# A change to a kernel

A Trainium2 kernel in Tile. Each change is traced through the code before it is run; then its result is given, and at the end why.

## The inputs

From the reference program:

~~~python
D_MODEL = 1024
BATCH = 1
SEQ = 1024
DEPTH = 2
HEAD_DIM = 64
D_MIX = D_MODEL
HA = (D_MIX // 2) // (2 * HEAD_DIM)
HB = (D_MIX // 4) // HEAD_DIM
HC = (D_MIX // 4) // HEAD_DIM
WA = HA * 2 * HEAD_DIM
WB = HB * HEAD_DIM
WC = HC * HEAD_DIM
ROT_DIM = HEAD_DIM // 4
ROPE_THETA = 500000.0
Q_BLOCK = 128
LN_EPS = 1e-5
SUBLN_EPS = 1e-5
DEEPNORM_ALPHA = (2 * DEPTH) ** 0.25
DEEPNORM_BETA = (8 * DEPTH) ** -0.25
SPLIT_SIZES = (WA, WA, WA, WA, WB, WB, WB, HB, WB, WC, WC, WC, WC)
VALUE_SEGMENTS = (2, 6, 11)
D_IN = sum(SPLIT_SIZES)
SPLIT_POINTS = tuple(int(v) for v in np.cumsum(SPLIT_SIZES)[:-1])
kernel_name = 'hybrid_diff_fox_stickbreak_heads'
_drawn_inputs = setup_inputs
def setup_inputs(seed: int = 0) -> dict:
    key = jax.random.key(seed)
    ks = jax.random.split(key, 13)
    x = jax.random.normal(ks[0], (BATCH, SEQ, D_MODEL), jnp.float32)
    ln_in_g = 1.0 + 0.02 * jax.random.normal(ks[1], (D_MODEL,), jnp.float32)
    ln_in_b = 0.02 * jax.random.normal(ks[2], (D_MODEL,), jnp.float32)
    col_scale = jnp.concatenate([
        jnp.full((n,), DEEPNORM_BETA if i in VALUE_SEGMENTS else 1.0, jnp.float32)
        for i, n in enumerate(SPLIT_SIZES)])
    w_in = (jax.random.normal(ks[3], (DEPTH, D_MODEL, D_IN), jnp.float32)
            * (D_MODEL ** -0.5) * col_scale)
    b_forget = 1.0 + 0.1 * jax.random.normal(ks[4], (DEPTH, HB), jnp.float32)
    lambda_q1 = 0.1 * jax.random.normal(ks[5], (DEPTH, HEAD_DIM), jnp.float32)
    lambda_k1 = 0.1 * jax.random.normal(ks[6], (DEPTH, HEAD_DIM), jnp.float32)
    lambda_q2 = 0.1 * jax.random.normal(ks[7], (DEPTH, HEAD_DIM), jnp.float32)
    lambda_k2 = 0.1 * jax.random.normal(ks[8], (DEPTH, HEAD_DIM), jnp.float32)
    subln_g = 1.0 + 0.02 * jax.random.normal(ks[9], (DEPTH, 2 * HEAD_DIM), jnp.float32)
    w_out = (jax.random.normal(ks[10], (DEPTH, D_MIX, D_MODEL), jnp.float32)
             * (D_MIX ** -0.5) * DEEPNORM_BETA)
    ln_g = 1.0 + 0.02 * jax.random.normal(ks[11], (DEPTH, D_MODEL), jnp.float32)
    ln_b = 0.02 * jax.random.normal(ks[12], (DEPTH, D_MODEL), jnp.float32)
    return {'x': x, 'ln_in_g': ln_in_g, 'ln_in_b': ln_in_b, 'w_in': w_in,
            'b_forget': b_forget, 'lambda_q1': lambda_q1, 'lambda_k1': lambda_k1,
            'lambda_q2': lambda_q2, 'lambda_k2': lambda_k2, 'subln_g': subln_g,
            'w_out': w_out, 'ln_g': ln_g, 'ln_b': ln_b}
def setup_inputs(seed=0):
    import zlib
    import numpy as np
    out = dict(_drawn_inputs(seed))
    spreads = {}
    factors = {'b_forget': 64.0,
     'lambda_q1': 5.308,
     'lambda_q2': 3.882,
     'lambda_k2': 5.603,
     'subln_g': 8.0}
    for name, (base, spread) in spreads.items():
        noise = np.random.default_rng([zlib.crc32(name.encode()), seed]).standard_normal(out[name].shape)
        drawn = base * np.exp(spread * noise) if base else spread * noise
        out[name] = __import__('jax').numpy.asarray(drawn.astype(out[name].dtype))
    for name, factor in factors.items():
        out[name] = (out[name] * factor).astype(out[name].dtype)
    return out
~~~

## The kernel

This version passes the check below.

~~~python
import math
from contextlib import ExitStack
import concourse.bass as bass
import concourse.tile as tile
from concourse import mybir
from concourse._compat import with_exitstack
F32 = mybir.dt.float32
F32R = mybir.dt.float32r
AF = mybir.ActivationFunctionType
ALU = mybir.AluOpType
PSUM = bass.MemoryType.PSUM
DRAM = bass.MemoryType.DRAM
P = 128
D = 1024
S = 1024
NB = S // P
NK = D // P
DEPTH = 2
HALF = 512
EPS = 1e-5
ALPHA = (2 * DEPTH) ** 0.25
QSCALE = 0.125
AQ, AK, AV, AG = 0, 512, 1024, 1536
BQ, BK, BV, BF, BG = 2048, 2304, 2560, 2816, 2820
CQ, CK, CV, CG = 3076, 3332, 3588, 3844
def f32(ap):
    return ap.bitcast(F32)
def row_pieces(n):
    cut = {640: 384, 768: 384, 896: 512, 1024: 512}.get(n, n)
    return [(0, cut)] + ([(cut, n)] if cut < n else [])
SCORE_US = [2 * sum(0.0945 if b - a == P else (b - a) / 2370 for a, b in row_pieces((i + 1) * P)) for i in range(NB)]
LAG = (0, 1, 2, 4)
@with_exitstack
def tile_trunk(ctx, tc, x, ln_in_g, ln_in_b, w_in, b_forget, lambda_q1, lambda_k1, lambda_q2,
               lambda_k2, subln_g, w_out, ln_g, ln_b, c_ident, c_mask, c_tri, c_rope, out):
    nc = tc.nc
    const = ctx.enter_context(tc.tile_pool(name="const", bufs=1))
    sb = ctx.enter_context(tc.tile_pool(name="sb", bufs=1))
    tiny = ctx.enter_context(tc.tile_pool(name="tiny", bufs=3))
    ps = ctx.enter_context(tc.tile_pool(name="ps", bufs=1, space=PSUM))
    dr = ctx.enter_context(tc.tile_pool(name="dr", bufs=1, space=DRAM))
    bufs = {"hT": 4, "K": 4, "Q1": 8, "Q2": 4, "e": 4, "wT": 2, "v": 2, "praw": 2, "y": 2, "gate": 1,
            "ou": 2, "wraw": 3, "whi": 5, "wlo": 5, "xy": 1, "yp": 1, "cs": 1}
    pbufs = {"acc": 2, "S": 4, "T": 2}
    def big(tag, name, shape=(P, S), dt=F32):
        return sb.tile(list(shape), dt, tag=tag, name=name, bufs=bufs[tag])
    def bank(tag, name, shape=(P, HALF)):
        return ps.tile(list(shape), F32, tag=tag, name=name, bufs=pbufs[tag])
    ident = const.tile([P, P], F32, name="ident")
    mask = const.tile([P, D + P], F32, name="mask")
    mhalf = const.tile([P, 4], F32, name="mhalf")
    h_dram = [dr.tile([S, D], F32, name=f"h_dram{l}") for l in range(DEPTH)]
    y_dram = [dr.tile([D, S], F32, name=f"y_dram{l}") for l in range(DEPTH)]
    c_dram = [dr.tile([NB * 4, P], F32, name=f"c_dram{l}") for l in range(DEPTH)]
    def load_gb(g_row, b_row, key):
        gt, bt = big("praw", f"lng_{key}"), big("praw", f"lnb_{key}")
        nc.sync.dma_start(gt, g_row.partition_broadcast(P))
        nc.sync.dma_start(bt, b_row.partition_broadcast(P))
        return gt, bt
    def norm_block(r, gt, bt, key, on_act=False):
        mv = tiny.tile([P, 2], F32, tag="mv", name=f"mv_{key}")
        if on_act:
            junk = big("Q1", f"junk_{key}", (P, HALF))
            sm = tiny.tile([P, 4], F32, tag="sm", name=f"sm_{key}")
            for a in range(2):
                nc.scalar.activation(junk, r[:, a * HALF:(a + 1) * HALF], AF.Copy, accum_out=sm[:, a:a + 1])
            nc.vector.tensor_scalar(mv[:, 0:1], sm[:, 0:1], sm[:, 1:2], 1.0 / D, ALU.add, ALU.mult)
            nc.vector.tensor_scalar(mv[:, 1:2], mv[:, 0:1], -1.0, None, ALU.mult)
            for a in range(2):
                nc.scalar.activation(junk, r[:, a * HALF:(a + 1) * HALF], AF.Square, bias=mv[:, 1:2],
                                     accum_out=sm[:, 2 + a:3 + a])
            nc.vector.tensor_tensor(mv[:, 1:2], sm[:, 2:3], sm[:, 3:4], ALU.add)
            nc.vector.tensor_scalar(mv[:, 1:2], mv[:, 1:2], 1.0 / D, None, ALU.mult)
        else:
            st = tiny.tile([P, 2, 6], F32, tag="st", name=f"st_{key}")
            for a in range(2):
                nc.vector.bn_stats(st[:, a, :], r[:, a * HALF:(a + 1) * HALF])
            nc.vector.bn_aggr(mv, st)
        rs = tiny.tile([P, 1], F32, tag="rs", name=f"rs_{key}")
        nc.gpsimd.tensor_scalar(rs, mv[:, 1:2], EPS, None, ALU.add)
        nc.gpsimd.tensor_tensor(rs, rs, mhalf[:, 0:1], ALU.pow)
        nc.vector.scalar_tensor_tensor(r, r, mv[:, 0:1], gt, ALU.subtract, ALU.mult)
        nc.vector.scalar_tensor_tensor(r, r, rs, bt, ALU.mult, ALU.add)
        return r
    def new_ht(key):
        return [[big("hT", f"hT_{key}_{a}_{b}", (P, NK, HALF), F32R) for b in range(2)] for a in range(2)]
    def spread(h, blk, hts, key):
        half, c = divmod(blk, 4)
        hi, lo = hts[half]
        cols = slice(c * P, (c + 1) * P)
        for n in range(2):
            t = bank("T", f"ht_ps_{key}_{n}")
            for k in range(4):
                m = (4 * n + k) * P
                nc.tensor.transpose(out=t[:, k * P:(k + 1) * P], in_=h[:, m:m + P], identity=ident)
            t3 = t.rearrange("p (k s) -> p k s", k=4)
            hs = hi[:, 4 * n:4 * n + 4, cols]
            nc.scalar.copy(hs, t3)
            nc.vector.tensor_tensor(lo[:, 4 * n:4 * n + 4, cols], t3, f32(hs), ALU.subtract)
    def split_w(raw, shape, key, lo_engine=None):
        hi, lo = big("whi", f"whi_{key}", shape, F32R), big("wlo", f"wlo_{key}", shape, F32R)
        nc.scalar.copy(hi, raw)
        (lo_engine or nc.gpsimd).tensor_tensor(lo, raw, f32(hi), ALU.subtract)
        return hi, lo
    def load_w(layer, col, n, key, lo_engine=None):
        kn = 4 if n == P else 2
        res = []
        for k in range(0, NK, kn):
            raw = big("wraw", f"wr_{key}_{k}", (P, kn, n))
            src = w_in[layer, k * P:(k + kn) * P, col:col + n].rearrange("(k p) c -> p k c", p=P)
            nc.sync.dma_start(raw, src)
            hi, lo = split_w(raw, (P, kn, n), f"{key}_{k}", lo_engine)
            res += [(hi[:, j, :], lo[:, j, :]) for j in range(kn)]
        return res
    def proj_cols(hts, w, evac, key):
        for half in range(2):
            hhi, hlo = hts[half]
            acc = bank("acc", f"acc_{key}_{half}")
            for k in range(NK):
                whi, wlo = w[k]
                nc.tensor.matmul(acc, lhsT=whi, rhs=hhi[:, k, :], start=k == 0, stop=False)
                nc.tensor.matmul(acc, lhsT=whi, rhs=hlo[:, k, :], start=False, stop=False)
                nc.tensor.matmul(acc, lhsT=wlo, rhs=hhi[:, k, :], start=False, stop=k == NK - 1)
                yield 0.65
            evac(half, acc)
    def proj_rows(hts, ws, n, evac, key):
        for blk in range(NB):
            hhi, hlo = hts[blk // 4]
            c = slice((blk % 4) * P, (blk % 4 + 1) * P)
            acc = bank("acc", f"acr_{key}_{blk}")
            for k in range(NK):
                whi, wlo = ws[k]
                nc.tensor.matmul(acc[:, :n], lhsT=hhi[:, k, c], rhs=whi, start=k == 0, stop=False)
                nc.tensor.matmul(acc[:, :n], lhsT=hhi[:, k, c], rhs=wlo, start=False, stop=False)
                nc.tensor.matmul(acc[:, :n], lhsT=hlo[:, k, c], rhs=whi, start=False, stop=k == NK - 1)
                yield 0.33
            evac(blk, acc)
    def split_rows(src, dst, cols, scale):
        for s in range(2):
            a, b = slice(64 * s, 64 * s + 64), slice(64 - 64 * s, 128 - 64 * s)
            hi = dst[s][a, cols]
            nc.scalar.activation(hi, src[a], AF.Copy, scale=scale)
            if scale == 1.0:
                nc.vector.tensor_tensor(dst[s][b, cols], src[a], f32(hi), ALU.subtract)
            else:
                nc.vector.scalar_tensor_tensor(dst[s][b, cols], src[a], scale, f32(hi), ALU.mult, ALU.subtract)
    def swapped(q1, key, halves):
        res = [[None, None], [None, None]]
        for half in halves:
            for s in range(2):
                q2 = big("Q2", f"Q2_{key}_{s}_{half}", (P, HALF), F32R)
                nc.sync.dma_start(f32(q2)[0:64], f32(q1[s][half])[64:128])
                nc.sync.dma_start(f32(q2)[64:128], f32(q1[s][half])[0:64])
                res[s][half] = q2
        return res
    def proj_gate(layer, hts, col, y, key):
        w = load_w(layer, col, P, f"g{key}")
        def evac(half, acc):
            cs = slice(half * HALF, (half + 1) * HALF)
            g = big("gate", f"gate_{key}_{half}", (P, HALF))
            nc.scalar.activation(g, acc, AF.Silu)
            nc.vector.tensor_tensor(y[:, cs], y[:, cs], g, ALU.mult)
        yield from proj_cols(hts, w, evac, f"g{key}")
    def proj_v(layer, hts, col, n, key, fx=None, ws=None):
        v = big("v", f"v_{key}", (P, NB, 256))
        ws = ws or load_w(layer, col, n, f"v{key}")
        def evac(blk, acc):
            nc.vector.tensor_copy(v[:, blk, :], acc[:, :256])
            if fx is not None:
                x_t, bias = fx
                nc.vector.tensor_tensor(x_t[:, blk * 4:blk * 4 + 4], acc[:, 256:260], bias, ALU.add)
        yield from proj_rows(hts, ws, n, evac, f"v{key}")
        return v
    def proj_heads(layer, hts, col, is_q, key, rope=None):
        scale = QSCALE if is_q else 1.0
        res = [[None, None], [None, None]] if is_q else [None, None]
        raw = big("praw", f"praw_{key}") if rope is not None else None
        def dest(half):
            if is_q:
                for s in range(2):
                    res[s][half] = big("Q1", f"Q1_{key}_{s}_{half}", (P, HALF), F32R)
                return [res[s][half] for s in range(2)], slice(0, HALF)
            if half == 0:
                for s in range(2):
                    res[s] = big("K", f"K_{key}_{s}", (P, S), F32R)
            return res, slice(half * HALF, (half + 1) * HALF)
        def evac(half, acc):
            if rope is None:
                d, cs = dest(half)
                split_rows(acc, d, cs, scale)
                return
            hs = slice(half * HALF, (half + 1) * HALF)
            nc.scalar.activation(raw[:, hs], acc, AF.Copy, scale=scale)
            xy, yp = big("xy", f"xy_{key}_{half}", (64, HALF)), big("yp", f"yp_{key}_{half}", (32, HALF))
            for s in range(2):
                r0 = 64 * s
                nc.sync.dma_start(xy[16 * s:16 * s + 16], raw[r0:r0 + 16, hs])
                nc.sync.dma_start(xy[32 + 16 * s:32 + 16 * s + 8], raw[r0 + 8:r0 + 16, hs])
                nc.sync.dma_start(xy[32 + 16 * s + 8:32 + 16 * s + 16], raw[r0:r0 + 8, hs])
            nc.gpsimd.tensor_tensor(xy, xy, rope[:, hs], ALU.mult)
            nc.sync.dma_start(yp, xy[32:64])
            nc.gpsimd.tensor_tensor(xy[0:32], xy[0:32], yp, ALU.add)
            for s in range(2):
                nc.sync.dma_start(raw[64 * s:64 * s + 16, hs], xy[16 * s:16 * s + 16])
            d, cs = dest(half)
            split_rows(raw[:, hs], d, cs, 1.0)
        yield from proj_cols(hts, load_w(layer, col, P, key), evac, key)
        return res
    def scores(i, kst, q1, q2, key):
        half, rows = i // 4, slice((i % 4) * P, (i % 4 + 1) * P)
        res = []
        for a, b in row_pieces((i + 1) * P):
            sc = bank("S", f"S_{key}_{a}")
            nc.tensor.matmul(sc[:, :b - a], lhsT=q1[half][:, rows], rhs=kst[:, a:b], start=True, stop=False)
            nc.tensor.matmul(sc[:, :b - a], lhsT=q2[half][:, rows], rhs=kst[:, a:b], start=False, stop=True)
            res.append((a, b, sc[:, :b - a]))
        return res
    def neg_max(pieces, other, e, key):
        lowest = 3.0e38
        for a, b, sc in pieces:
            nm = tiny.tile([P, 1], F32, tag="nm", name=f"nm_{key}_{a}", bufs=6)
            nc.vector.tensor_tensor_reduce(e[:, a:b], sc, other[:, a:b], -1.0, lowest, ALU.add, ALU.min, nm)
            lowest = nm
        return lowest
    def transposed(w, i, key):
        n = (i + 1) * P
        wt = big("wT", f"wT_{key}")
        for a in range(0, n, HALF):
            m = min(HALF, n - a)
            t = bank("T", f"T_{key}_{a}")
            for c in range(0, m, P):
                nc.tensor.transpose(out=t[:, c:c + P], in_=w[:, a + c:a + c + P], identity=ident)
            if a == 0:
                nc.scalar.copy(wt[:, a:a + m], t[:, :m])
            else:
                nc.vector.tensor_copy(wt[:, a:a + m], t[:, :m])
        return wt
    def attn_a(layer, head, kst, q1, q2, v, vcol, y, nlam, sg):
        key = f"A{layer}{head}"
        z1 = tiny.tile([P, NB], F32, tag="z1", name=f"z1_{key}", bufs=2)
        ws, wts, ous = {}, {}, {}
        def soft(i):
            n = (i + 1) * P
            es = []
            for s in range(2):
                k2 = f"{key}_{i}_{s}"
                sc = scores(i, kst[s], q1[s], q2[s], k2)
                e = big("e", f"e_{k2}")
                nm = neg_max(sc, mask[:, D + P - n:], e, k2)
                z = z1[:, i:i + 1] if s == 0 else tiny.tile([P, 1], F32, tag="z2", name=f"z2_{k2}")
                nc.scalar.activation(e[:, :n], e[:, :n], AF.Exp, bias=nm, scale=-1.0, accum_out=z)
                es.append(e)
            c = tiny.tile([P, 1], F32, tag="c", name=f"c_{key}_{i}")
            nc.vector.reciprocal(c, z)
            nc.vector.scalar_tensor_tensor(c, c, nlam, z1[:, i:i + 1], ALU.mult, ALU.mult)
            nc.vector.scalar_tensor_tensor(es[0][:, :n], es[1][:, :n], c, es[0][:, :n], ALU.mult, ALU.add)
            ws[i] = es[0]
            return 2 * SCORE_US[i]
        def turn(i):
            wts[i] = transposed(ws.pop(i), i, f"{key}_{i}")
            return 0.11 * (i + 1)
        def mix(i):
            wt = wts.pop(i)
            o = bank("T", f"O_{key}_{i}")
            for j in range(i + 1):
                nc.tensor.matmul(o[:, :P], lhsT=wt[:, j * P:(j + 1) * P], rhs=v[:, j, vcol:vcol + P],
                                 start=j == 0, stop=j == i)
            if i % 4 == 0:
                ous[i // 4] = big("ou", f"ou_{key}_{i}", (P, 4, P))
            nc.vector.tensor_copy(ous[i // 4][:, i % 4, :], o[:, :P])
            return 0.22 * (i + 1)
        def close(i):
            if i % 4 != 3:
                return 0.0
            ou, cs = ous.pop(i // 4), slice(i - 3, i + 1)
            t = bank("T", f"To_{key}_{i}")
            ss = tiny.tile([P, 4], F32, tag="ss", name=f"ss_{key}_{i}", bufs=2)
            rs = tiny.tile([P, 4], F32, tag="rsa", name=f"rsa_{key}_{i}", bufs=2)
            for b in range(4):
                nc.scalar.activation(t[:, b * P:(b + 1) * P], ou[:, b, :], AF.Square, scale=P ** -0.5,
                                     accum_out=ss[:, b:b + 1])
            nc.vector.scalar_tensor_tensor(rs, z1[:, cs], EPS, z1[:, cs], ALU.mult, ALU.mult)
            nc.vector.tensor_tensor(rs, rs, ss, ALU.add)
            nc.gpsimd.tensor_tensor(rs, rs, mhalf, ALU.pow)
            for b in range(4):
                nc.vector.tensor_scalar(ou[:, b, :], ou[:, b, :], rs[:, b:b + 1], None, ALU.mult)
                nc.tensor.transpose(out=t[:, b * P:(b + 1) * P], in_=ou[:, b, :], identity=ident)
            nc.vector.tensor_scalar(y[:, (i - 3) * P:(i + 1) * P], t, sg, None, ALU.mult)
            return 0.44
        return [(i, soft, turn, mix, close) for i in range(NB)]
    def attn_pair(layer, kind, pair, kst, q1, q2, v, y, negc=None):
        key = f"{kind}{layer}{pair}"
        ws, wts = {}, {}
        def soft(i):
            n = (i + 1) * P
            for s in range(2):
                k2 = f"{key}_{i}_{s}"
                sc = scores(i, kst[s], q1[s], q2[s], k2)
                if kind == "B":
                    diag = negc[s][:, n - P:n]
                    nc.gpsimd.tensor_tensor(diag, diag, mask[:, D:], ALU.add)
                    w = big("e", f"e_{k2}")
                    nm = neg_max(sc, negc[s], w, k2)
                    z = tiny.tile([P, 1], F32, tag="z2", name=f"z2_{k2}")
                    nc.scalar.activation(w[:, :n], w[:, :n], AF.Exp, bias=nm, scale=-1.0, accum_out=z)
                    nc.vector.reciprocal(z, z)
                    nc.vector.tensor_scalar(w[:, :n], w[:, :n], z, None, ALU.mult)
                else:
                    f, w = big("e", f"f_{k2}"), big("e", f"s_{k2}")
                    for a, b, p in sc:
                        nc.scalar.activation(f[:, a:b], p, AF.Sigmoid, scale=-1.0)
                        nc.scalar.activation(w[:, a:b], p, AF.Sigmoid)
                    fr = f[:, :n][:, ::-1]
                    nc.vector.tensor_tensor_scan(fr, fr, mask[:, :n], 0.0, ALU.mult, ALU.max)
                    nc.gpsimd.memset(w[:, n - 1:n], 0.0)
                    nc.vector.tensor_tensor(w[:, :n - 1], w[:, :n - 1], f[:, 1:n], ALU.mult)
                ws[i, s] = w
            return 2 * SCORE_US[i]
        def turn(i):
            wts[i] = [transposed(ws.pop((i, s)), i, f"{key}_{i}_{s}") for s in range(2)]
            return 0.22 * (i + 1)
        def mix(i):
            wt = wts.pop(i)
            o = bank("T", f"O_{key}_{i}")
            for j in range(i + 1):
                for s in range(2):
                    vc = (2 * pair + s) * 64
                    nc.tensor.matmul(o[64 * s:64 * s + 64, :P], lhsT=v[:, j, vc:vc + 64],
                                     rhs=wt[s][:, j * P:(j + 1) * P], start=j == 0, stop=j == i)
            nc.vector.tensor_copy(y[:, i * P:(i + 1) * P], o[:, :P])
            return 0.24 * (i + 1)
        order = range(NB) if kind == "C" else range(NB - 1, -1, -1)
        return [(i, soft, turn, mix, None) for i in order]
    def layer_scalars(layer):
        lam_init = 0.8 - 0.6 * math.exp(-0.3 * layer)
        ex = []
        for n, (a, b) in enumerate(((lambda_q1, lambda_k1), (lambda_q2, lambda_k2))):
            lt = big("ou", f"lt_{layer}{n}", (P, 2, 64))
            nc.sync.dma_start(lt[:, 0, :], a[layer].partition_broadcast(P))
            nc.sync.dma_start(lt[:, 1, :], b[layer].partition_broadcast(P))
            d = tiny.tile([P, 1], F32, tag="ld", name=f"ld_{layer}{n}", bufs=2)
            nc.vector.tensor_tensor_reduce(lt[:, 0, :], lt[:, 0, :], lt[:, 1, :], 1.0, 0.0, ALU.mult, ALU.add, d)
            nc.scalar.activation(d, d, AF.Exp)
            ex.append(d)
        nlam = tiny.tile([P, 1], F32, tag="nlam", name=f"nlam_{layer}", bufs=2)
        nc.vector.scalar_tensor_tensor(nlam, ex[1], -lam_init, ex[0], ALU.add, ALU.subtract)
        sg = tiny.tile([P, 1], F32, tag="sg", name=f"sg_{layer}", bufs=2)
        nc.sync.dma_start(sg, subln_g[layer].unsqueeze(1))
        nc.vector.tensor_scalar(sg, sg, 1.0 - lam_init, None, ALU.mult)
        bias = tiny.tile([P, 4], F32, tag="bf", name=f"bf_{layer}", bufs=2)
        nc.sync.dma_start(bias, b_forget[layer].partition_broadcast(P))
        return nlam, sg, bias
    def forget(layer, xt):
        n = NB * 4
        def t(nm):
            return tiny.tile([P, n], F32, tag=f"fg{nm}", name=f"fg{nm}_{layer}", bufs=1)
        a, u, w, d = t("a"), t("u"), t("w"), t("d")
        tri = big("ou", f"tri_{layer}", (P, 2, P))
        nc.sync.dma_start(tri, c_tri)
        nc.vector.scalar_tensor_tensor(a, xt, -1.0, xt, ALU.mult, ALU.max)
        nc.scalar.activation(u, a, AF.Exp, scale=-1.0)
        nc.vector.tensor_scalar(w, u, 1.0, None, ALU.add)
        nc.vector.scalar_tensor_tensor(d, w, -1.0, u, ALU.add, ALU.subtract)
        nc.vector.reciprocal(a, w)
        nc.vector.tensor_tensor(d, d, a, ALU.mult)
        nc.scalar.activation(w, w, AF.Ln)
        nc.vector.tensor_tensor(w, w, d, ALU.subtract)
        nc.vector.scalar_tensor_tensor(xt, xt, 0.0, w, ALU.min, ALU.subtract)
        c = bank("T", f"cps_{layer}")
        nc.tensor.matmul(c[:, :n], lhsT=tri[:, 0, :], rhs=xt, start=True, stop=False)
        for b in range(1, NB):
            nc.tensor.matmul(c[:, 4 * b:n], lhsT=tri[:, 1, :], rhs=xt[:, :n - 4 * b], start=False, stop=b == NB - 1)
        nc.vector.tensor_scalar(u, c[:, :n], -1.0, None, ALU.mult)
        ct = bank("T", f"ctp_{layer}")
        nc.tensor.transpose(out=ct[:n, :P], in_=u, identity=ident)
        cs = big("ou", f"cs_{layer}", (n, P))
        nc.vector.tensor_copy(cs, ct[:n, :P])
        nc.sync.dma_start(c_dram[layer], cs)
        negc = []
        cv = c_dram[layer].rearrange("(b h) s -> h b s", h=4)
        pair = big("v", f"negc_{layer}", (P, 2, NB, P))
        for hh, m in enumerate((big("cs", f"negc_{layer}0", (P, NB, P)), big("praw", f"negc_{layer}1", (P, NB, P)),
                                pair[:, 0], pair[:, 1])):
            nc.sync.dma_start(m, cv[hh].partition_broadcast(P))
            negc.append(m.rearrange("p b s -> p (b s)"))
        return negc
    OUT_ORDER = (6, 7, 0, 1, 2, 3, 4, 5)
    def load_wout(layer):
        halves = []
        def take(tag):
            name = f"wo_{layer}_{len(halves)}"
            size = {"K": 2, "v": 4, "cs": 2}.get(tag, 1)
            t = big(tag, name, (P, size, HALF), F32R)
            halves.extend(t[:, m, :] for m in range(size))
        for tag, count in (("K", 2), ("Q1", 4), ("xy", 1), ("yp", 1), ("cs", 1), ("Q1", 4), ("Q2", 4), ("K", 2), ("v", 2)):
            for _ in range(count):
                take(tag)
        res = {}
        for n, e in enumerate(OUT_ORDER):
            his, los = halves[4 * n:4 * n + 2], halves[4 * n + 2:4 * n + 4]
            for a in range(2):
                raw = big("wraw", f"wor_{layer}_{e}_{a}", (P, HALF))
                nc.sync.dma_start(raw, w_out[layer, e * P:(e + 1) * P, a * HALF:(a + 1) * HALF])
                nc.scalar.copy(his[a], raw)
                nc.vector.tensor_tensor(los[a], raw, f32(his[a]), ALU.subtract)
            res[e] = list(zip(his, los))
        return res
    def out_block(layer, blk, wo, ylast, key):
        rows = slice(blk * P, (blk + 1) * P)
        yhi, ylo = big("e", f"yhi_{key}", (P, NK, P), F32R), big("e", f"ylo_{key}", (P, NK, P), F32R)
        for e0, en in ((0, 4), (4, 1), (6, 2)):
            raw = big("wraw", f"yr_{key}_{e0}", (P, en, P))
            nc.sync.dma_start(raw, y_dram[layer][e0 * P:(e0 + en) * P, rows].rearrange("(k p) s -> p k s", p=P))
            nc.scalar.copy(yhi[:, e0:e0 + en, :], raw)
            nc.gpsimd.tensor_tensor(ylo[:, e0:e0 + en, :], raw, f32(yhi[:, e0:e0 + en, :]), ALU.subtract)
        r = big("y", f"r_{key}")
        nc.sync.dma_start(r, h_dram[layer][rows, :])
        accs = [bank("S", f"aco_{key}_{a}") for a in range(2)]
        for a in range(2):
            cs = slice(a * HALF, (a + 1) * HALF)
            for n, e in enumerate(OUT_ORDER):
                whi, wlo = wo[e][a]
                if e == 5:
                    yh, yl = ylast[0][:, rows], ylast[1][:, rows]
                else:
                    yh, yl = yhi[:, e, :], ylo[:, e, :]
                nc.tensor.matmul(accs[a], lhsT=yh, rhs=whi, start=n == 0, stop=False)
                nc.tensor.matmul(accs[a], lhsT=yh, rhs=wlo, start=False, stop=False)
                nc.tensor.matmul(accs[a], lhsT=yl, rhs=whi, start=False, stop=n == NK - 1)
            nc.vector.scalar_tensor_tensor(r[:, cs], r[:, cs], ALPHA, accs[a], ALU.mult, ALU.add)
        return r
    nc.vector.memset(mhalf, -0.5)
    gt = bt = wv0 = None
    hts = new_ht("0")
    for blk in range(NB):
        r = big("e" if blk < 4 else "K", f"x_{blk}")
        nc.sync.dma_start(r, x[0, blk * P:(blk + 1) * P, :])
        if blk == 0:
            gt, bt = load_gb(ln_in_g, ln_in_b, "in")
            nc.sync.dma_start(ident, c_ident)
            wv0 = load_w(0, CV, 256, "vC00", nc.vector)
        norm_block(r, gt, bt, f"in{blk}", blk % 2 == 1)
        spread(r, blk, hts, f"in{blk}")
        nc.sync.dma_start(h_dram[0][blk * P:(blk + 1) * P, :], r)
    nc.sync.dma_start(mask, c_mask)
    COLS = {"q": {"C": CQ, "A": AQ, "B": BQ}, "k": {"C": CK, "A": AK, "B": BK}, "g": {"C": CG, "A": AG, "B": BG}}
    EBASE = {"A": 0, "B": 4, "C": 6}
    START = ("vC0", "qC0", "kC0")
    FOLLOW = {"C0": ("qC1", "kC1", "qA0"), "C1": ("kA0", "vA0", "gC0", "qA1"), "A0": ("kA1", "gC1", "vA2", "qA2"),
              "A1": ("kA2", "gA0", "qA3"), "A2": ("kA3", "gA1", "vB0"), "A3": ("qB0", "kB0", "gA2"),
              "B0": ("qB1", "kB1", "gA3"), "B1": ("gB0", "gB1")}
    for layer in range(DEPTH):
        got, vs, ys, extra = {}, {}, {}, {}
        def project(step):
            op, kind, n = step[0], step[1], int(step[2])
            u = step[1:]
            key = f"{op}{kind}{layer}{n}"
            if op in "qk":
                got[step] = yield from proj_heads(layer, hts, COLS[op][kind] + P * n, op == "q", key,
                                                  extra["rope"] if kind == "A" else None)
                if op == "q":
                    got["2" + u] = swapped(got[step], key, (1, 0) if kind == "B" else (0, 1))
            elif op == "v":
                col, width = {"C": (CV, 256), "A": (AV + P * n, 256), "B": (BV, 260)}[kind]
                fx = None
                if kind == "B":
                    xt = tiny.tile([P, NB * 4], F32, tag="fx", name=f"fx_{layer}", bufs=1)
                    fx = (xt, extra["bias"])
                vs[u] = vs[f"{kind}{n + 1}"] = yield from proj_v(
                    layer, hts, col, width, key, fx, wv0 if layer == 0 and kind == "C" else None)
                if kind == "B":
                    extra["negc"] = forget(layer, xt)
            else:
                y = ys.pop(u)
                yield from proj_gate(layer, hts, COLS["g"][kind] + P * n, y, key)
                if u != "B1":
                    e = EBASE[kind] + n
                    nc.sync.dma_start(y_dram[layer][e * P:(e + 1) * P, :], y)
                    return
                extra["ylast"] = yl = (big("wT", f"ylhi_{layer}", (P, S), F32R), big("wT", f"yllo_{layer}", (P, S), F32R))
                for a in range(2):
                    cs = slice(a * HALF, (a + 1) * HALF)
                    nc.scalar.copy(yl[0][:, cs], y[:, cs])
                    nc.vector.tensor_tensor(yl[1][:, cs], y[:, cs], f32(yl[0][:, cs]), ALU.subtract)
        for step in START:
            for _ in project(step):
                pass
        extra["rope"] = big("cs", f"rope_{layer}", (64, S))
        nc.sync.dma_start(extra["rope"], c_rope)
        nlam, sg, extra["bias"] = layer_scalars(layer)
        pipe, cursor, finished = [], 0, {}
        def advance():
            nonlocal cursor
            cost = 0.0
            for stage, lag in reversed(list(enumerate(LAG))):
                at = cursor - lag
                if 0 <= at < len(pipe):
                    u, blk = pipe[at]
                    if blk[1 + stage] is not None:
                        cost += blk[1 + stage](blk[0])
                    if stage == len(LAG) - 1:
                        finished[u] = finished.get(u, 0) + 1
            cursor += 1
            return cost
        for u, steps in FOLLOW.items():
            kind, m = u[0], int(u[1])
            key = f"{kind}{layer}{m}"
            q1, kst, q2 = got.pop("q" + u), got.pop("k" + u), got.pop("2" + u)
            y = ys[u] = big("y", f"y_{key}")
            if kind == "A":
                blocks = attn_a(layer, m, kst, q1, q2, vs[u], (m % 2) * P, y, nlam, sg)
            else:
                blocks = attn_pair(layer, kind, m, kst, q1, q2, vs[u], y,
                                   extra["negc"][2 * m:2 * m + 2] if kind == "B" else None)
            pipe += [(u, blk) for blk in blocks]
            fill_all = sum({"v": 21.0}.get(st[0], 10.4) for st in steps)
            attn_all = 2 * sum(SCORE_US) + (0.33 if kind == "A" else 0.46) * 36
            filled = attended = 0.0
            for step in steps:
                if step[0] == "g":
                    while finished.get(step[1:], 0) < NB:
                        attended += advance()
                for cost in project(step):
                    filled += cost
                    while cursor < len(pipe) and attended / attn_all < filled / fill_all:
                        attended += advance()
            while cursor < len(pipe):
                advance()
        ylast = extra["ylast"]
        gt, bt = load_gb(ln_g[layer], ln_b[layer], f"l{layer}")
        wo = load_wout(layer)
        last = layer == DEPTH - 1
        nxt = None if last else new_ht(str(layer + 1))
        for blk in range(NB):
            key = f"o{layer}{blk}"
            r = out_block(layer, blk, wo, ylast, key)
            norm_block(r, gt, bt, key)
            rows = slice(blk * P, (blk + 1) * P)
            if last:
                nc.sync.dma_start(out[0, rows, :], r)
            else:
                spread(r, blk, nxt, key)
                nc.sync.dma_start(h_dram[layer + 1][rows, :], r)
        hts = nxt
_INS = ["x", "ln_in_g", "ln_in_b", "w_in", "b_forget", "lambda_q1", "lambda_k1", "lambda_q2",
        "lambda_k2", "subln_g", "w_out", "ln_g", "ln_b"]
def _constants():
    import numpy as np
    ident = np.eye(P, dtype=np.float32)
    qi, ki = np.arange(P)[:, None], np.arange(P)[None, :]
    inv = np.float32(500000.0) ** (-np.arange(0, 16, 2, dtype=np.float32) / np.float32(16))
    ang = (np.arange(S, dtype=np.float32)[:, None] * inv[None, :].astype(np.float32)).astype(np.float32)
    cos, sin = np.cos(ang).T.astype(np.float32), np.sin(ang).T.astype(np.float32)
    return {
        "c_ident": ident,
        "c_mask": np.concatenate([ident[:, ::-1], np.zeros((P, D - P), np.float32),
                                  np.where(ki <= qi, 0.0, -1e30).astype(np.float32)], axis=1),
        "c_tri": np.stack([(qi <= ki).astype(np.float32), np.ones((P, P), np.float32)], axis=1),
        "c_rope": np.concatenate([np.tile(np.concatenate([cos, cos]), (2, 1)),
                                  np.tile(np.concatenate([-sin, sin]), (2, 1))]),
    }
def kernel(**inputs):
    import numpy as np
    import concourse.bacc as bacc
    from concourse.bass_utils import run_bass_kernel_spmd
    nc = bacc.Bacc("TRN2", target_bir_lowering=False, num_devices=1)
    arrays, args = {}, []
    for name, a in [(n, inputs[n]) for n in _INS] + list(_constants().items()):
        a = np.ascontiguousarray(a)
        arrays[f"in_{name}_dram"] = a
        args.append(nc.dram_tensor(f"in_{name}_dram", a.shape, mybir.dt.from_np(a.dtype), kind="ExternalInput").ap())
    args.append(nc.dram_tensor("out_dram", (1, S, D), F32, kind="ExternalOutput").ap())
    with tile.TileContext(nc) as tc:
        tile_trunk(tc, *args)
    r = run_bass_kernel_spmd(nc, [arrays], core_ids=[0])
    return r.results[0]["out_dram"]
~~~

## The check

Each version is built for the chip and then run in the instruction-level simulator with its race detector on. The run must end, and the outputs must be finite and agree with the reference within bounds. A version can fail by a data race, a semaphore race, a deadlock, NaN or inf, wrong values, a read of memory that it has not written, or a refusal by the build. The simulator fills memory that was never written with NaN and refuses most reads of bytes that still belong to an earlier tile. Tile gives a tile its slot at its first write; tiles of one tag take their slots in the order in which the code first writes them, while other ready work may be reordered; a deadlock over slots is found when the kernel is built. The race detector takes semaphore waits and drains, with what follows from them, as order. Queue order serves between TensorE's matmuls and transposes, except in the row-tile case below; on another engine it does not order a compute instruction's write after an earlier compute instruction's read, whatever the distance. It also counts as data races, when nothing orders them, two engines on one PSUM bank and 32-partition quadrant, reads included; two matmuls from different row tiles of one tiling mode into one bank and quadrant; and two Pool instructions in which different Q7 cores both read or both write the same 16 partitions, the cores being counted from each operand's start partition. A wait on an engine's compute instruction covers its earlier compute instructions. Most reads of SBUF or PSUM bytes last written under another tensor's name are refused, padding included.

## Change 1, to the kernel above

~~~diff
--- before.py
+++ after.py
@@ -29,7 +29,8 @@
     cut = {640: 384, 768: 384, 896: 512, 1024: 512}.get(n, n)
     return [(0, cut)] + ([(cut, n)] if cut < n else [])
 SCORE_US = [2 * sum(0.0945 if b - a == P else (b - a) / 2370 for a, b in row_pieces((i + 1) * P)) for i in range(NB)]
-LAG = (0, 1, 2, 4)
+LAG = (0, 1, 2, 3, 5)
+PARTNER = list(range(8, 16)) + list(range(8)) + list(range(16, 32))
 @with_exitstack
 def tile_trunk(ctx, tc, x, ln_in_g, ln_in_b, w_in, b_forget, lambda_q1, lambda_k1, lambda_q2,
                lambda_k2, subln_g, w_out, ln_g, ln_b, c_ident, c_mask, c_tri, c_rope, out):
@@ -40,7 +41,7 @@
     ps = ctx.enter_context(tc.tile_pool(name="ps", bufs=1, space=PSUM))
     dr = ctx.enter_context(tc.tile_pool(name="dr", bufs=1, space=DRAM))
     bufs = {"hT": 4, "K": 4, "Q1": 8, "Q2": 4, "e": 4, "wT": 2, "v": 2, "praw": 2, "y": 2, "gate": 1,
-            "ou": 2, "wraw": 3, "whi": 5, "wlo": 5, "xy": 1, "yp": 1, "cs": 1}
+            "ou": 2, "wraw": 3, "whi": 5, "wlo": 5, "xy": 1, "cos": 1, "sin": 1}
     pbufs = {"acc": 2, "S": 4, "T": 2}
     def big(tag, name, shape=(P, S), dt=F32):
         return sb.tile(list(shape), dt, tag=tag, name=name, bufs=bufs[tag])
@@ -53,7 +54,7 @@
     y_dram = [dr.tile([D, S], F32, name=f"y_dram{l}") for l in range(DEPTH)]
     c_dram = [dr.tile([NB * 4, P], F32, name=f"c_dram{l}") for l in range(DEPTH)]
     def load_gb(g_row, b_row, key):
-        gt, bt = big("praw", f"lng_{key}"), big("praw", f"lnb_{key}")
+        gt, bt = big("cos", f"lng_{key}"), big("sin", f"lnb_{key}")
         nc.sync.dma_start(gt, g_row.partition_broadcast(P))
         nc.sync.dma_start(bt, b_row.partition_broadcast(P))
         return gt, bt
@@ -165,16 +166,15 @@
         v = big("v", f"v_{key}", (P, NB, 256))
         ws = ws or load_w(layer, col, n, f"v{key}")
         def evac(blk, acc):
-            nc.vector.tensor_copy(v[:, blk, :], acc[:, :256])
+            nc.scalar.copy(v[:, blk, :], acc[:, :256])
             if fx is not None:
                 x_t, bias = fx
                 nc.vector.tensor_tensor(x_t[:, blk * 4:blk * 4 + 4], acc[:, 256:260], bias, ALU.add)
         yield from proj_rows(hts, ws, n, evac, f"v{key}")
         return v
-    def proj_heads(layer, hts, col, is_q, key, rope=None):
+    def proj_heads(layer, hts, col, is_q, key, rope, done):
         scale = QSCALE if is_q else 1.0
         res = [[None, None], [None, None]] if is_q else [None, None]
-        raw = big("praw", f"praw_{key}") if rope is not None else None
         def dest(half):
             if is_q:
                 for s in range(2):
@@ -185,27 +185,20 @@
                     res[s] = big("K", f"K_{key}_{s}", (P, S), F32R)
             return res, slice(half * HALF, (half + 1) * HALF)
         def evac(half, acc):
-            if rope is None:
-                d, cs = dest(half)
-                split_rows(acc, d, cs, scale)
-                return
-            hs = slice(half * HALF, (half + 1) * HALF)
-            nc.scalar.activation(raw[:, hs], acc, AF.Copy, scale=scale)
-            xy, yp = big("xy", f"xy_{key}_{half}", (64, HALF)), big("yp", f"yp_{key}_{half}", (32, HALF))
-            for s in range(2):
-                r0 = 64 * s
-                nc.sync.dma_start(xy[16 * s:16 * s + 16], raw[r0:r0 + 16, hs])
-                nc.sync.dma_start(xy[32 + 16 * s:32 + 16 * s + 8], raw[r0 + 8:r0 + 16, hs])
-                nc.sync.dma_start(xy[32 + 16 * s + 8:32 + 16 * s + 16], raw[r0:r0 + 8, hs])
-            nc.gpsimd.tensor_tensor(xy, xy, rope[:, hs], ALU.mult)
-            nc.sync.dma_start(yp, xy[32:64])
-            nc.gpsimd.tensor_tensor(xy[0:32], xy[0:32], yp, ALU.add)
-            for s in range(2):
-                nc.sync.dma_start(raw[64 * s:64 * s + 16, hs], xy[16 * s:16 * s + 16])
+            src = acc
+            if rope is not None:
+                hs = slice(half * HALF, (half + 1) * HALF)
+                src = big("praw", f"praw_{key}_{half}", (P, HALF))
+                other = big("xy", f"xy_{key}_{half}", (P, HALF))
+                nc.vector.stream_shuffle(other, acc, PARTNER)
+                nc.vector.tensor_tensor(src, acc, rope[0][:, hs], ALU.mult)
+                nc.gpsimd.tensor_tensor(other, other, rope[1][:, hs], ALU.mult)
+                nc.gpsimd.tensor_tensor(src, src, other, ALU.add)
             d, cs = dest(half)
-            split_rows(raw[:, hs], d, cs, 1.0)
+            split_rows(src, d, cs, scale)
+            if half == 1:
+                done(res)
         yield from proj_cols(hts, load_w(layer, col, P, key), evac, key)
-        return res
     def scores(i, kst, q1, q2, key):
         half, rows = i // 4, slice((i % 4) * P, (i % 4 + 1) * P)
         res = []
@@ -272,8 +265,8 @@
         def close(i):
             if i % 4 != 3:
                 return 0.0
-            ou, cs = ous.pop(i // 4), slice(i - 3, i + 1)
-            t = bank("T", f"To_{key}_{i}")
+            ou, cs = ous[i // 4], slice(i - 3, i + 1)
+            t = bank("T", f"sq_{key}_{i}")
             ss = tiny.tile([P, 4], F32, tag="ss", name=f"ss_{key}_{i}", bufs=2)
             rs = tiny.tile([P, 4], F32, tag="rsa", name=f"rsa_{key}_{i}", bufs=2)
             for b in range(4):
@@ -284,10 +277,17 @@
             nc.gpsimd.tensor_tensor(rs, rs, mhalf, ALU.pow)
             for b in range(4):
                 nc.vector.tensor_scalar(ou[:, b, :], ou[:, b, :], rs[:, b:b + 1], None, ALU.mult)
+            return 0.0
+        def emit(i):
+            if i % 4 != 3:
+                return 0.0
+            ou = ous.pop(i // 4)
+            t = bank("T", f"To_{key}_{i}")
+            for b in range(4):
                 nc.tensor.transpose(out=t[:, b * P:(b + 1) * P], in_=ou[:, b, :], identity=ident)
             nc.vector.tensor_scalar(y[:, (i - 3) * P:(i + 1) * P], t, sg, None, ALU.mult)
             return 0.44
-        return [(i, soft, turn, mix, close) for i in range(NB)]
+        return [(i, soft, turn, mix, close, emit) for i in range(NB)]
     def attn_pair(layer, kind, pair, kst, q1, q2, v, y, negc=None):
         key = f"{kind}{layer}{pair}"
         ws, wts = {}, {}
@@ -330,7 +330,7 @@
             nc.vector.tensor_copy(y[:, i * P:(i + 1) * P], o[:, :P])
             return 0.24 * (i + 1)
         order = range(NB) if kind == "C" else range(NB - 1, -1, -1)
-        return [(i, soft, turn, mix, None) for i in order]
+        return [(i, soft, turn, mix, None, None) for i in order]
     def layer_scalars(layer):
         lam_init = 0.8 - 0.6 * math.exp(-0.3 * layer)
         ex = []
@@ -379,7 +379,7 @@
         negc = []
         cv = c_dram[layer].rearrange("(b h) s -> h b s", h=4)
         pair = big("v", f"negc_{layer}", (P, 2, NB, P))
-        for hh, m in enumerate((big("cs", f"negc_{layer}0", (P, NB, P)), big("praw", f"negc_{layer}1", (P, NB, P)),
+        for hh, m in enumerate((big("cos", f"negc_{layer}0", (P, NB, P)), big("sin", f"negc_{layer}1", (P, NB, P)),
                                 pair[:, 0], pair[:, 1])):
             nc.sync.dma_start(m, cv[hh].partition_broadcast(P))
             negc.append(m.rearrange("p b s -> p (b s)"))
@@ -389,10 +389,10 @@
         halves = []
         def take(tag):
             name = f"wo_{layer}_{len(halves)}"
-            size = {"K": 2, "v": 4, "cs": 2}.get(tag, 1)
+            size = {"K": 2, "v": 4}.get(tag, 1)
             t = big(tag, name, (P, size, HALF), F32R)
             halves.extend(t[:, m, :] for m in range(size))
-        for tag, count in (("K", 2), ("Q1", 4), ("xy", 1), ("yp", 1), ("cs", 1), ("Q1", 4), ("Q2", 4), ("K", 2), ("v", 2)):
+        for tag, count in (("K", 2), ("Q1", 4), ("praw", 2), ("xy", 1), ("ou", 1), ("Q1", 4), ("Q2", 4), ("K", 2), ("v", 2)):
             for _ in range(count):
                 take(tag)
         res = {}
@@ -446,8 +446,8 @@
     COLS = {"q": {"C": CQ, "A": AQ, "B": BQ}, "k": {"C": CK, "A": AK, "B": BK}, "g": {"C": CG, "A": AG, "B": BG}}
     EBASE = {"A": 0, "B": 4, "C": 6}
     START = ("vC0", "qC0", "kC0")
-    FOLLOW = {"C0": ("qC1", "kC1", "qA0"), "C1": ("kA0", "vA0", "gC0", "qA1"), "A0": ("kA1", "gC1", "vA2", "qA2"),
-              "A1": ("kA2", "gA0", "qA3"), "A2": ("kA3", "gA1", "vB0"), "A3": ("qB0", "kB0", "gA2"),
+    FOLLOW = {"C0": ("qC1", "kC1", "vA0"), "C1": ("qA0", "kA0", "gC0"), "A0": ("qA1", "kA1", "gC1", "vA2"),
+              "A1": ("qA2", "kA2", "gA0"), "A2": ("qA3", "kA3", "gA1", "vB0"), "A3": ("qB0", "kB0", "gA2"),
               "B0": ("qB1", "kB1", "gA3"), "B1": ("gB0", "gB1")}
     for layer in range(DEPTH):
         got, vs, ys, extra = {}, {}, {}, {}
@@ -456,10 +456,12 @@
             u = step[1:]
             key = f"{op}{kind}{layer}{n}"
             if op in "qk":
-                got[step] = yield from proj_heads(layer, hts, COLS[op][kind] + P * n, op == "q", key,
-                                                  extra["rope"] if kind == "A" else None)
-                if op == "q":
-                    got["2" + u] = swapped(got[step], key, (1, 0) if kind == "B" else (0, 1))
+                def done(res):
+                    got[step] = res
+                    if op == "q":
+                        got["2" + u] = swapped(res, key, (1, 0) if kind == "B" else (0, 1))
+                yield from proj_heads(layer, hts, COLS[op][kind] + P * n, op == "q", key,
+                                      extra["rope"] if kind == "A" else None, done)
             elif op == "v":
                 col, width = {"C": (CV, 256), "A": (AV + P * n, 256), "B": (BV, 260)}[kind]
                 fx = None
@@ -485,8 +487,11 @@
         for step in START:
             for _ in project(step):
                 pass
-        extra["rope"] = big("cs", f"rope_{layer}", (64, S))
-        nc.sync.dma_start(extra["rope"], c_rope)
+        extra["rope"] = []
+        for n, tag in enumerate(("cos", "sin")):
+            t = big(tag, f"{tag}_{layer}")
+            nc.sync.dma_start(t, c_rope[n])
+            extra["rope"].append(t)
         nlam, sg, extra["bias"] = layer_scalars(layer)
         pipe, cursor, finished = [], 0, {}
         def advance():
@@ -556,8 +561,8 @@
         "c_mask": np.concatenate([ident[:, ::-1], np.zeros((P, D - P), np.float32),
                                   np.where(ki <= qi, 0.0, -1e30).astype(np.float32)], axis=1),
         "c_tri": np.stack([(qi <= ki).astype(np.float32), np.ones((P, P), np.float32)], axis=1),
-        "c_rope": np.concatenate([np.tile(np.concatenate([cos, cos]), (2, 1)),
-                                  np.tile(np.concatenate([-sin, sin]), (2, 1))]),
+        "c_rope": np.stack([np.concatenate([cos, cos, np.ones((48, S), np.float32)] * 2),
+                            np.concatenate([-sin, sin, np.zeros((48, S), np.float32)] * 2)]),
     }
 def kernel(**inputs):
     import numpy as np
~~~

### Trace

1. Hunks in order.
- `LAG` becomes five stages (0,1,2,3,5); `PARTNER` is a 32-entry list.
- `bufs`: `yp` and `cs` go, `cos` and `sin` (1 each) come.
- `load_gb` moves from `praw` to `cos`/`sin`.
- `proj_v` copies v by ScalarE.
- `proj_heads`: `stream_shuffle`, one VectorE multiply, two Pool operations replace the DMAs; `praw` and `xy` are (P, HALF); results go through `done`.
- `close` is cut into `close` (bank `sq`) and `emit` (bank `To`); `attn_pair` gets an extra None.
- `forget`: negc goes into `cos` and `sin`.
- `load_wout`: tags `praw` 2, `xy` 1, `ou` 1 replace `xy`, `yp`, `cs`.
- `FOLLOW` is reordered; `project` defines `done`; rope is two tiles; `c_rope` is (2,128,S).

2. Rope arithmetic. Do the rows match? `c_rope[0]` has cos(8), cos(8), ones(48), twice: 128 rows. `PARTNER` exchanges 0..7 with 8..15 in each 32-partition quadrant. Row 0 gives x0·cos − x8·sin, and row 8 gives x8·cos + x0·sin, as before. Quadrants 1 and 3 are also exchanged, but there sin is 0 and cos is 1, so `src` keeps acc. The scale 0.125 now comes after, through `split_rows(src, d, cs, scale)`; a power of two changes nothing. Values hold.

3. Operands. `stream_shuffle(other, acc, PARTNER)` reads one PSUM tensor and writes SBUF on VectorE. `tensor_tensor(src, acc, rope[0][:, hs], ...)` has one PSUM input. The Pool operations touch only `other`, `src` and rope, all in SBUF and all from partition 0, so each Q7 core keeps its own 16 partitions. In `split_rows` the two SBUF inputs `src[a]` and `hi` both start at 64·s, in one quadrant. Legal as far as the printed lines show.

4. `proj_v`: ScalarE reads `acc[:, :256]`, VectorE reads columns 256:260 of the same bank. The Trainium skill's PSUM page counts even two reads as a collision, but Tile serialises a same-bank pair of two engines inside one tensor. No race here.

5. `done`. Is a later step's name captured? Each `project` call has its own `step`, `op`, `u`, `key`, and `done(res)` runs in evac of half 1, after both halves are set. `got` is filled before the next unit pops it.

6. `load_wout` count: K 4 + Q1 4 + praw 2 + xy 1 + ou 1 + Q1 4 + Q2 4 + K 4 + v 8 = 32, as 8·4 needs. The `ou` slot is 4·128·4 = 2 KiB, which equals (P,1,HALF). Space: `cs` 4, `yp` 2, `praw` 8 become `cos` 4, `sin` 4, `praw` 4, so it shrinks by 2 KiB.

7. `cos`/`sin` order: ln_in rows, rope, negc, ln rows. negc is written in `forget`, after qA3 and kA3, which are the last rope readers; ln rows come after B's last reads in code order. No cycle on these.

8. `v` (2 slots): vC0, vA0, then vA2 after gC1, which waits until C1 is finished; vB0 after gA1, which waits for A1. Those releases are earlier in the code. The pair in `forget` takes vA2's slot once A3 is over; its only readers are B1's blocks, so A3 does not depend on it.

9. `ou` (2 slots) under the new lags. `mix(i)` at i%4==0 makes `ous[i//4]`. Take A2: `pipe` entries 32..39, `cursor` 32 at its start because each unit ends with `while cursor < len(pipe): advance()`.
- `mix(0)` (entry 32) at cursor 34: `ous[0]`.
- `close(3)` (entry 35) at cursor 38.
- `mix(4)` (entry 36) at cursor 38: `ous[1]`.
- `emit(3)` at cursor 35+5 = 40, `emit(7)` at 44.
Within attention alone, the next `mix(0)` is at 42, after `emit(3)`, so two slots do. Does anything else ask for `ou` while both are held? `forget` does: `tri = big("ou", ...)` and `cs = big("ou", ...)`.

10. Where is the cursor when `forget` is traced? It runs after the last yield of `vB0`, the last step of A2: ("qA3", "kA3", "gA1", "vB0"). `fill_all` = 3·10.4 + 21 = 52.2. `filled` at the last yield = 48·0.65 + 64·0.33 = 31.2 + 21.12 = 52.32, a ratio above 1.
The eight advances at cursors 32..39 cost 2·sum(SCORE_US) + 0.33·36 plus two emits of A1 (entry 27 at cursor 32, entry 31 at 36), which is attn_all + 0.88.
The last of them, at cursor 39, costs soft(7) = 4·1024/2370 ≈ 1.73, turn(6) = 0.77, mix(5) = 1.32: about 3.8. So before it `attended` is about attn_all − 2.9, below the ratio, and the loop makes it. `gA1` forces only up to cursor 37. Hence cursor = 40 when the generator resumes into `forget`. Advance 40 is not yet traced.

11. So at `forget` both `ous[0]` and `ous[1]` of A2 hold the slots, and the last readers of `ous[0]`, the transposes of `emit(3)`, are traced later, in A3. In the earlier code `close` with lag 4 did this at cursor 39, before `forget`.

12. Could Tile simply run `emit(3)` ahead of `tri`? It may reorder ready work, but `emit(3)` writes `bank("T", To_...)`, and T's tiles are first written in code order. `forget` traces `c = bank("T", f"cps_{layer}")` earlier than that `To`. The first write of `cps` is `nc.tensor.matmul(c[:, :n], lhsT=tri[:, 0, :], ...)`, which needs the tri DMA, which needs an `ou` slot. The ring:
- tri's DMA waits for the release of `ous[0]` (or `ous[1]`);
- that release waits for the transposes into `To_A02_3` (for `ous[1]`, `To_A02_7`);
- that `To` waits its turn in T behind `cps_0`;
- `cps_0` waits for tri.
Every link is on one of two tags with two slots each, and no schedule removes one. A free second T slot is no help, since the turn is by order of first write.

13. Remaining places: `sq` is written by Square and never read, only its accumulators are; `emit` writes `To` fully before the y write reads it. `PARTNER` has 32 entries. Nothing there comes earlier than step 12.

14. Weighing: the rope rewrite holds, and the split of `close` leaves two `ou` tiles open at the moment `forget` asks for a third, while their release stands behind `forget` in tag `T`. This is certain in layer 0 and would be found when the kernel is built. The forecast is a deadlock over slots.

Verdict before the run: it deadlocks (chance of passing: 4 in 100).

### Result

The version deadlocked.

~~~text
DeadlockException: Deadlock detected!
Tile tri_0_4477 (needed by I-4478, InstDMACopy from kernel.py::359) is waiting for a slot of tag 'ou' of pool 'sb' (bufs=2); all of that tag's slots are held by ou_A02_0_3854, ou_A02_4_4215.
Tile e_A03_2_1_4687 (needed by I-4689, InstCustomDveAnt from kernel.py::215) is waiting for a slot of tag 'e' of pool 'sb' (bufs=4); all of that tag's slots are held by e_A02_7_0_4373, e_A03_0_0_4559, e_A03_1_0_4613, e_A03_2_0_4680.
Tile S_A03_4_0_384_4798 (needed by I-4799, InstMatmult from kernel.py::207) is waiting for a slot of tag 'S' of pool 'ps' (bufs=4); all of that tag's slots are held by S_A03_2_1_0_4684, S_A03_3_0_0_4746, S_A03_3_1_0_4753, S_A03_4_0_0_4795.
Tile Q2_qB00_0_0_4714 (needed by I-4715, InstDMACopy from kernel.py::153) is waiting for a slot of tag 'Q2' of pool 'sb' (bufs=4); all of that tag's slots are held by Q2_qA03_0_1_3798, Q2_qA03_1_1_3801, Q2_qB00_0_1_4708, Q2_qB00_1_1_4711.
Tile gate_gA02_1_5089 (needed by I-5090, InstActivation from kernel.py::162) is waiting for a slot of tag 'gate' of pool 'sb' (bufs=1); all of that tag's slots are held by gate_gA02_0_5012.
Tile acc_kB01_0_5320 (needed by I-5321, InstMatmult from kernel.py::122) is waiting for a slot of tag 'acc' of pool 'ps' (bufs=2); all of that tag's slots are held by acc_ggA02_1_5015, acc_qB01_1_5197.
Tile Q1_qB01_0_1_5290 (needed by I-5292, InstActivation from kernel.py::143) is waiting for a slot of tag 'Q1' of pool 'sb' (bufs=8); all of that tag's slots are held by Q1_qA03_0_1_3786, Q1_qA03_1_1_3787, Q1_qB00_0_0_4629, Q1_qB00_0_1_4702, Q1_qB00_1_0_4630, Q1_qB00_1_1_4703, Q1_qB01_0_0_5191, Q1_qB01_1_0_5192.
Tile whi_ggB00_4_6118 (needed by I-6120, InstTensorCopy from kernel.py::103) is waiting for a slot of tag 'whi' of pool 'sb' (bufs=5); all of that tag's slots are held by whi_ggA03_0_5602, whi_ggA03_4_5608, whi_ggB00_0_6112, whi_kB01_0_5310, whi_kB01_4_5316.
[cut]
~~~

## Trying a fix

Steps 9 to 12 found it: `tri_0_4477` waits for `ou` (bufs=2), held by `ou_A02_0_3854` and `ou_A02_4_4215`. Repair must give `forget` a slot while both stay open. A third `ou` slot does so and keeps the lags; step 6's 2 KiB saving pays for it.

~~~diff
--- before.py
+++ after.py
@@ -42,5 +42,5 @@
     dr = ctx.enter_context(tc.tile_pool(name="dr", bufs=1, space=DRAM))
     bufs = {"hT": 4, "K": 4, "Q1": 8, "Q2": 4, "e": 4, "wT": 2, "v": 2, "praw": 2, "y": 2, "gate": 1,
-            "ou": 2, "wraw": 3, "whi": 5, "wlo": 5, "xy": 1, "cos": 1, "sin": 1}
+            "ou": 3, "wraw": 3, "whi": 5, "wlo": 5, "xy": 1, "cos": 1, "sin": 1}
     pbufs = {"acc": 2, "S": 4, "T": 2}
     def big(tag, name, shape=(P, S), dt=F32):
~~~

`tri` takes the third slot. Its readers, the matmuls into `cps`, precede the write of `cs`, so `cs` can reuse it; A3's first `ou` tile comes after the store of `cs`. Tag `T` then moves on to `To`. Space returns to the passing kernel's total. The other waits in the message look like consequences, but the message is cut, and `stream_shuffle` from PSUM has not yet been run. Chance of passing: 86 in 100.

The patched version passed the check.

The pass confirms that a third `ou` slot opens the ring; the patched version was not run on a chip. It cures the fault, keeps the whole change and gives up the 2 KiB that the change saved. "Repair must give `forget` a slot while both stay open" is too strong: a lag of 4 for `emit` would put `emit(3)` at cursor 39, before `forget`; that was not run.

## Why change 1 failed

The rule comes from Tile's slots and the order of first writes: a request for a full tag can be met only by a release, and when the release of every tile that holds one of the tag's slots has readers that stand behind that request in another tag's order, none ever comes. The `T` link follows from this rule and the code; the printed part of the message does not show it. Before the change `close`, at lag 4, held the transposes, so those that read `ous[0]` were traced ahead of `forget`.

On a chip. The build stops while the instructions are being ordered, so no program exists and nothing reaches a chip.

The trace in hindsight. The forecast of a deadlock was right, and steps 9 to 12 decided it. The recount agrees: `filled` 52.32 against `fill_all` 52.2, and a last advance of about 3.82, so the loop reaches cursor 40. The message confirms both holders and the waiting tile of steps 9 to 11, not the `T` half of step 12.

The patched version's pass, with the rope, shuffle, `cos`/`sin` and `load_wout` changes left in place, bears out steps 2 to 8 for the simulator as far as one run of all of them together can.

To carry over. When a stage that releases a tile is given a larger lag, count that tag's open tiles at each point where code outside the pipeline asks for the same tag, and follow whether their last reader is queued behind that code in another tag.
